# Compression MLP's second layer with a four-fold replicated activation tile and shared scratch, plus a split of the seven-product operand sums in the feed-forward slots

A Trainium2 kernel in Tile, reviewed for correctness before it was run.

## The reference

~~~python
import numpy as np
import jax, jax.numpy as jnp
from jax import lax
D_MODEL = 1024
BATCH = 1
SEQ = 256
DEPTH = 1
HEAD_DIM = 64
ROT_DIM = HEAD_DIM // 4
ROPE_THETA = 500000.0
NORM_EPS = 1e-6
NSA_HEADS = 8
NSA_KV_GROUPS = 2
NSA_GROUP_SIZE = NSA_HEADS // NSA_KV_GROUPS
CMP_BLOCK = 32
CMP_STRIDE = 16
SEL_BLOCK = 64
SEL_TOPN = 16
WINDOW = 512
NSA_Q_CHUNK = 32
MOBA_HEADS = 8
MOBA_BLOCK = 256
MOBA_TOPK = 3
MOBA_Q_CHUNK = 16
D_FF = 4 * D_MODEL
NSA_WIDTH = NSA_HEADS * HEAD_DIM
KV_WIDTH = NSA_KV_GROUPS * HEAD_DIM
MOBA_WIDTH = MOBA_HEADS * HEAD_DIM
OFF_KV = NSA_WIDTH
OFF_GN = OFF_KV + 6 * KV_WIDTH
OFF_M = OFF_GN + 3 * NSA_HEADS
OFF_GM = OFF_M + 3 * MOBA_WIDTH
IN_WIDTH = OFF_GM + 2 * D_MODEL
kernel_name = "hybrid_nsa_moba_gated_block"
def rmsnorm(x, g):
    xf = x.astype(jnp.float32)
    y = xf * lax.rsqrt(jnp.mean(xf * xf, axis=-1, keepdims=True) + NORM_EPS)
    return (y * g.astype(jnp.float32)).astype(x.dtype)
def rope_tables(seq):
    inv = ROPE_THETA ** (-jnp.arange(0, ROT_DIM, 2, dtype=jnp.float32) / ROT_DIM)
    ang = jnp.arange(seq, dtype=jnp.float32)[:, None] * inv[None, :]
    return jnp.cos(ang), jnp.sin(ang)
def partial_rope(x, cos, sin):
    half = ROT_DIM // 2
    x1 = x[..., :half].astype(jnp.float32)
    x2 = x[..., half:ROT_DIM].astype(jnp.float32)
    c = cos[:, None, :]
    s = sin[:, None, :]
    rot = jnp.concatenate([x1 * c - x2 * s, x1 * s + x2 * c], axis=-1).astype(x.dtype)
    return jnp.concatenate([rot, x[..., ROT_DIM:]], axis=-1)
def masked_softmax(s, mask):
    s = jnp.where(mask, s.astype(jnp.float32), -jnp.inf)
    m = jnp.max(s, axis=-1, keepdims=True)
    m = jnp.where(jnp.isfinite(m), m, 0.0)
    p = jnp.where(mask, jnp.exp(s - m), 0.0)
    return p / jnp.maximum(jnp.sum(p, axis=-1, keepdims=True), 1e-30)
def compress_blocks(k, pe, w1, w2):
    b, seq, g, d = k.shape
    n_cmp = (seq - CMP_BLOCK) // CMP_STRIDE + 1
    idx = jnp.arange(n_cmp)[:, None] * CMP_STRIDE + jnp.arange(CMP_BLOCK)[None, :]
    kb = k[:, idx] + pe[None, None, :, None, :]
    kb = jnp.transpose(kb, (0, 3, 1, 2, 4)).reshape(b, g, n_cmp, CMP_BLOCK * d)
    return jax.nn.gelu(kb @ w1) @ w2
def cmp_to_sel_overlap(n_cmp, n_blk):
    i = np.arange(n_cmp)[:, None]
    j = np.arange(n_blk)[None, :]
    start = i * CMP_STRIDE
    end = start + CMP_BLOCK - 1
    return ((end >= j * SEL_BLOCK) & (start <= j * SEL_BLOCK + SEL_BLOCK - 1)).astype(np.float32)
def nsa_attention(q, q_rot, kc, vc, ks, vs, kw, vw, gates):
    b, g, r, seq, d = q.shape
    n_cmp = kc.shape[2]
    n_blk = seq // SEL_BLOCK
    n_top = min(SEL_TOPN, n_blk)
    scale = d ** -0.5
    qc_n = NSA_Q_CHUNK
    overlap = jnp.asarray(cmp_to_sel_overlap(n_cmp, n_blk))
    ks_blk = ks.reshape(b, g, n_blk, SEL_BLOCK, d)
    vs_blk = vs.reshape(b, g, n_blk, SEL_BLOCK, d)
    kw_pad = jnp.pad(kw, ((0, 0), (0, 0), (WINDOW, 0), (0, 0)))
    vw_pad = jnp.pad(vw, ((0, 0), (0, 0), (WINDOW, 0), (0, 0)))
    cmp_end = jnp.arange(n_cmp) * CMP_STRIDE + CMP_BLOCK - 1
    blk_ids = jnp.arange(n_blk)
    bi = jnp.arange(b)[:, None, None, None]
    gi = jnp.arange(g)[None, :, None, None]
    def chunk(c):
        t0 = c * qc_n
        t = t0 + jnp.arange(qc_n)
        qq = lax.dynamic_slice_in_dim(q, t0, qc_n, axis=3)
        qr = lax.dynamic_slice_in_dim(q_rot, t0, qc_n, axis=3)
        gc = lax.dynamic_slice_in_dim(gates, t0, qc_n, axis=3)
        s_cmp = jnp.einsum('bgrqd,bgnd->bgrqn', qq, kc) * scale
        p_cmp = masked_softmax(s_cmp, cmp_end[None, :] <= t[:, None])
        o_cmp = jnp.einsum('bgrqn,bgnd->bgrqd', p_cmp.astype(vc.dtype), vc)
        imp = jnp.einsum('bgrqn,nj->bgqj', p_cmp, overlap)
        cur = t // SEL_BLOCK
        jj = blk_ids[None, :]
        forced = (jj == 0) | (jj == cur[:, None]) | (jj == cur[:, None] - 1)
        imp = jnp.where(forced, jnp.inf, imp)
        imp = jnp.where(jj <= cur[:, None], imp, -jnp.inf)
        _, top_i = lax.top_k(imp, n_top)
        ksel = ks_blk[bi, gi, top_i]
        vsel = vs_blk[bi, gi, top_i]
        s_sel = jnp.einsum('bgrqd,bgqnld->bgrqnl', qr, ksel) * scale
        kpos = top_i[..., None] * SEL_BLOCK + jnp.arange(SEL_BLOCK)
        m_sel = kpos <= t[:, None, None]
        p_sel = masked_softmax(s_sel.reshape(b, g, r, qc_n, -1),
                               m_sel[:, :, None].reshape(b, g, 1, qc_n, -1))
        o_sel = jnp.einsum('bgrqm,bgqmd->bgrqd', p_sel.astype(vs.dtype),
                           vsel.reshape(b, g, qc_n, -1, d))
        kwin = lax.dynamic_slice_in_dim(kw_pad, t0, WINDOW + qc_n, axis=2)
        vwin = lax.dynamic_slice_in_dim(vw_pad, t0, WINDOW + qc_n, axis=2)
        wpos = t0 - WINDOW + jnp.arange(WINDOW + qc_n)
        m_win = ((wpos[None, :] <= t[:, None]) & (wpos[None, :] > t[:, None] - WINDOW)
                 & (wpos[None, :] >= 0))
        s_win = jnp.einsum('bgrqd,bgkd->bgrqk', qr, kwin) * scale
        p_win = masked_softmax(s_win, m_win)
        o_win = jnp.einsum('bgrqk,bgkd->bgrqd', p_win.astype(vw.dtype), vwin)
        return gc[..., 0:1] * o_cmp + gc[..., 1:2] * o_sel + gc[..., 2:3] * o_win
    out = lax.map(chunk, jnp.arange(seq // qc_n))
    return jnp.transpose(out, (1, 0, 4, 2, 3, 5)).reshape(b, seq, g * r * d)
def moba_attention(q, k, v):
    b, h, seq, d = q.shape
    n_blk = -(-seq // MOBA_BLOCK)
    pad = n_blk * MOBA_BLOCK - seq
    scale = d ** -0.5
    qc_n = MOBA_Q_CHUNK
    kp = jnp.pad(k, ((0, 0), (0, 0), (0, pad), (0, 0)))
    vp = jnp.pad(v, ((0, 0), (0, 0), (0, pad), (0, 0)))
    k_blk = kp.reshape(b, h, n_blk, MOBA_BLOCK, d)
    v_blk = vp.reshape(b, h, n_blk, MOBA_BLOCK, d)
    k_mean = jnp.mean(k_blk.astype(jnp.float32), axis=3).astype(k.dtype)
    n_top = min(MOBA_TOPK, n_blk)
    blk_ids = jnp.arange(n_blk)
    bi = jnp.arange(b)[:, None, None, None]
    hi = jnp.arange(h)[None, :, None, None]
    def chunk(c):
        t0 = c * qc_n
        t = t0 + jnp.arange(qc_n)
        qq = lax.dynamic_slice_in_dim(q, t0, qc_n, axis=2)
        own = t0 // MOBA_BLOCK
        gate = jnp.einsum('bhqd,bhnd->bhqn', qq, k_mean).astype(jnp.float32)
        gate = jnp.where(blk_ids < own, gate, -jnp.inf)
        top_s, top_i = lax.top_k(gate, n_top)
        valid = top_s > -jnp.inf
        kg = k_blk[bi, hi, top_i]
        vg = v_blk[bi, hi, top_i]
        s_past = jnp.einsum('bhqd,bhqkld->bhqkl', qq, kg).reshape(b, h, qc_n, -1) * scale
        m_past = jnp.broadcast_to(valid[..., None], (b, h, qc_n, n_top, MOBA_BLOCK)).reshape(b, h, qc_n, -1)
        k_own = lax.dynamic_slice_in_dim(kp, own * MOBA_BLOCK, MOBA_BLOCK, axis=2)
        v_own = lax.dynamic_slice_in_dim(vp, own * MOBA_BLOCK, MOBA_BLOCK, axis=2)
        s_own = jnp.einsum('bhqd,bhld->bhql', qq, k_own) * scale
        m_own = (own * MOBA_BLOCK + jnp.arange(MOBA_BLOCK))[None, :] <= t[:, None]
        s = jnp.concatenate([s_past, s_own], axis=-1)
        m = jnp.concatenate([m_past, jnp.broadcast_to(m_own, (b, h, qc_n, MOBA_BLOCK))], axis=-1)
        p = masked_softmax(s, m).astype(v.dtype)
        n_past = n_top * MOBA_BLOCK
        return (jnp.einsum('bhqm,bhqmd->bhqd', p[..., :n_past], vg.reshape(b, h, qc_n, -1, d))
                + jnp.einsum('bhql,bhld->bhqd', p[..., n_past:], v_own))
    out = lax.map(chunk, jnp.arange(seq // qc_n))
    return jnp.transpose(out, (1, 0, 3, 2, 4)).reshape(b, seq, h * d)
def setup_inputs(seed: int = 0) -> dict:
    key = jax.random.key(seed)
    ks = jax.random.split(key, 17)
    f32 = jnp.float32
    def nrm(k, shape, fan_in):
        return jax.random.normal(k, shape, f32) * (fan_in ** -0.5)
    def gain(k, shape):
        return 1.0 + 0.01 * jax.random.normal(k, shape, f32)
    L = DEPTH
    return {
        "x": jax.random.normal(ks[0], (BATCH, SEQ, D_MODEL), f32),
        "norm1_g": gain(ks[1], (L, D_MODEL)),
        "w_in": nrm(ks[2], (L, D_MODEL, IN_WIDTH), D_MODEL),
        "cmp_pe_k": 0.02 * jax.random.normal(ks[3], (L, CMP_BLOCK, HEAD_DIM), f32),
        "cmp_pe_v": 0.02 * jax.random.normal(ks[4], (L, CMP_BLOCK, HEAD_DIM), f32),
        "cmp_k_w1": nrm(ks[5], (L, CMP_BLOCK * HEAD_DIM, HEAD_DIM), CMP_BLOCK * HEAD_DIM),
        "cmp_k_w2": nrm(ks[6], (L, HEAD_DIM, HEAD_DIM), HEAD_DIM),
        "cmp_v_w1": nrm(ks[7], (L, CMP_BLOCK * HEAD_DIM, HEAD_DIM), CMP_BLOCK * HEAD_DIM),
        "cmp_v_w2": nrm(ks[8], (L, HEAD_DIM, HEAD_DIM), HEAD_DIM),
        "w_up_nsa": nrm(ks[9], (L, NSA_WIDTH, D_MODEL), NSA_WIDTH),
        "w_up_moba": nrm(ks[10], (L, MOBA_WIDTH, D_MODEL), MOBA_WIDTH),
        "w_out": nrm(ks[11], (L, D_MODEL, D_MODEL), D_MODEL),
        "norm2_g": gain(ks[12], (L, D_MODEL)),
        "w_ff1": nrm(ks[13], (L, D_MODEL, D_FF), D_MODEL),
        "w_ff2": nrm(ks[14], (L, D_FF, D_MODEL), D_FF),
        "norm_f_g": gain(ks[15], (D_MODEL,)),
    }
def reference(x, norm1_g, w_in, cmp_pe_k, cmp_pe_v, cmp_k_w1, cmp_k_w2, cmp_v_w1, cmp_v_w2,
              w_up_nsa, w_up_moba, w_out, norm2_g, w_ff1, w_ff2, norm_f_g):
    b, seq, _ = x.shape
    cos, sin = rope_tables(seq)
    G, R, d = NSA_KV_GROUPS, NSA_GROUP_SIZE, HEAD_DIM
    for layer in range(DEPTH):
        h = rmsnorm(x, norm1_g[layer])
        proj = h @ w_in[layer]
        q_n = proj[..., :OFF_KV]
        kv_n = proj[..., OFF_KV:OFF_GN]
        g_n = proj[..., OFF_GN:OFF_M]
        qkv_m = proj[..., OFF_M:OFF_GM]
        g_m = proj[..., OFF_GM:]
        q = q_n.reshape(b, seq, NSA_HEADS, d)
        q_r = partial_rope(q, cos, sin)
        kv = kv_n.reshape(b, seq, 6, G, d)
        k_c, v_c, k_s, v_s, k_w, v_w = (kv[:, :, i] for i in range(6))
        k_s = partial_rope(k_s, cos, sin)
        k_w = partial_rope(k_w, cos, sin)
        kc = compress_blocks(k_c, cmp_pe_k[layer], cmp_k_w1[layer], cmp_k_w2[layer])
        vc = compress_blocks(v_c, cmp_pe_v[layer], cmp_v_w1[layer], cmp_v_w2[layer])
        to_q = lambda t: jnp.transpose(t.reshape(b, seq, G, R, d), (0, 2, 3, 1, 4))
        to_kv = lambda t: jnp.transpose(t, (0, 2, 1, 3))
        gates = jnp.transpose(
            jax.nn.sigmoid(g_n.astype(jnp.float32)).reshape(b, seq, G, R, 3),
            (0, 2, 3, 1, 4)).astype(x.dtype)
        y_nsa = nsa_attention(to_q(q), to_q(q_r), kc, vc, to_kv(k_s), to_kv(v_s),
                              to_kv(k_w), to_kv(v_w), gates)
        qkv = qkv_m.reshape(b, seq, 3, MOBA_HEADS, d)
        qm = partial_rope(qkv[:, :, 0], cos, sin)
        km = partial_rope(qkv[:, :, 1], cos, sin)
        vm = qkv[:, :, 2]
        y_moba = moba_attention(to_kv(qm), to_kv(km), to_kv(vm))
        gm = jax.nn.sigmoid(g_m.astype(jnp.float32)).astype(x.dtype)
        g_nsa = gm[..., :D_MODEL]
        g_moba = gm[..., D_MODEL:]
        mixed = g_nsa * (y_nsa @ w_up_nsa[layer]) + g_moba * (y_moba @ w_up_moba[layer])
        x = x + mixed @ w_out[layer]
        h2 = rmsnorm(x, norm2_g[layer])
        u = jax.nn.relu(h2 @ w_ff1[layer])
        x = x + (u * u) @ w_ff2[layer]
    return rmsnorm(x, norm_f_g)
_drawn_inputs = setup_inputs
def setup_inputs(seed=0):
    import zlib
    import numpy as np
    out = dict(_drawn_inputs(seed))
    spreads = {}
    factors = {'norm1_g': 8.0, 'cmp_pe_k': 24.138, 'cmp_pe_v': 64.0, 'norm2_g': 32.715, 'norm_f_g': 32.15}
    for name, (base, spread) in spreads.items():
        noise = np.random.default_rng([zlib.crc32(name.encode()), seed]).standard_normal(out[name].shape)
        drawn = base * np.exp(spread * noise) if base else spread * noise
        out[name] = __import__('jax').numpy.asarray(drawn.astype(out[name].dtype))
    for name, factor in factors.items():
        out[name] = (out[name] * factor).astype(out[name].dtype)
    return out
~~~

## The kernel before

This version passed the check below.

Parts that the change does not touch are left out, as marked.

~~~python
from contextlib import ExitStack
import concourse.bass as bass
import concourse.tile as tile
from concourse import mybir
from concourse._compat import with_exitstack
from concourse.masks import make_identity
F32 = mybir.dt.float32
F32R = mybir.dt.float32r
AF = mybir.ActivationFunctionType
ALU = mybir.AluOpType
AX = mybir.AxisListType.X
NEG = -3.0e38
NWARM = 14
EPS = 1e-6
NCMP = 15
NSEVEN = 14
CHUNKS = (
    [(s, i, n) for i in range(2) for s, n in (("kva", 1536), ("kvb", 1632))]
    + [(s, i, 2048) for s in ("q", "qm", "km", "vm") for i in range(2)]
    + [("gm", i, 2048) for i in range(8)]
    + [("upn", i, 2048) for i in range(2)]
    + [("upm", i, 2048) for i in range(2)]
# ... lines 23 to 27 left out
NCH = len(CHUNKS)
C_Q, C_QM, C_KM, C_VM, C_GM, C_UPN, C_UPM, C_WOUT, C_FF = (
    4, 6, 8, 10, 12, 20, 22, 24, 28)
K_MASK, K_COS, K_SIN, K_CMP, K_BDK, K_BDV, K_N = 0, 128, 160, 192, 222, 252, 380
S_PE, S_W2, S_N = 0, 32, 160
@with_exitstack
def hybrid_layer(ctx: ExitStack, tc: tile.TileContext, gxd, xr, w, w1c, small, const, gf, out):
    nc = tc.nc
    act, dve, pool, pe = nc.scalar, nc.vector, nc.gpsimd, nc.tensor
    PS = bass.MemoryType.PSUM
    wp = ctx.enter_context(tc.tile_pool(name="wp", bufs=3))
    cp = ctx.enter_context(tc.tile_pool(name="cp", bufs=1))
    ps = ctx.enter_context(tc.tile_pool(name="ps", bufs=1, space=PS))
    at_stack = ExitStack()
    ap_ = at_stack.enter_context(tc.tile_pool(name="att", bufs=1))
    early_stack = ExitStack()
    ps_e = early_stack.enter_context(tc.tile_pool(name="ps_e", bufs=1, space=PS))
    ctx.enter_context(tc.manual_schedule())
    def bank(tag, name):
        return ps.tile([128, 512], F32, name=name, tag=tag)
# ... lines 48 to 57 left out
    def s_tile(x):
        if "s" not in pools:
            early_stack.close()
            pools["s"] = at_stack.enter_context(tc.tile_pool(name="ps_s", bufs=1, space=PS))
        return pools["s"].tile([128, 2, 512], F32, name="S" + "ab"[x])
    raw, hi, lo = {}, {}, {}
    def raw_tile(c):
        raw[c] = wp.tile([128, 2048], F32, name="raw", bufs=4)
# ... lines 66 to 74 left out
    def split(c, part, parts=2, which=""):
# ... lines 76 to 78 left out
        if c not in hi:
            hi[c] = wp.tile([128, 2048], F32R, name="whi")
            lo[c] = wp.tile([128, 2048], F32R, name="wlo")
# ... lines 82 to 87 left out
    ident = cp.tile([128, 128], F32, name="ident")
    mhalf = cp.tile([128, 4], F32, name="mhalf")
    ones = cp.tile([128, 2], F32, name="ones")
    sm = cp.tile([128, S_N], F32, name="sm")
    kc_ = cp.tile([128, K_N], F32, name="kc")
    kE = ap_.tile([128, 2, 16, 32], F32, name="kE")
    raw1 = ap_.tile([128, 64], F32, name="raw1")
    gsum = ap_.tile([128, 32], F32, name="gsum")
    bdk = ap_.tile([128, 32], F32, name="bdk")
    w1 = ap_.tile([128, 2, 16, 64], F32, name="w1", tag="w1")
    xsq = ap_.tile([128, 8, 256], F32, name="xsq", tag="early")
    gx = cp.tile([128, 16 + 2048], F32, name="gx")
# ... lines 100 to 138 left out
    pe_sb = sm[:, S_PE:S_PE + 32].rearrange("p (s l) -> p s l", s=2)
    w2 = sm[:, S_W2:S_W2 + 128]
    cmask = kc_[:, K_MASK:K_MASK + 128]
    cos = kc_[:, K_COS:K_COS + 32].rearrange("p (t d) -> p t d", t=2)
    sin = kc_[:, K_SIN:K_SIN + 32].rearrange("p (t d) -> p t d", t=2)
    cmpm = kc_[:, K_CMP:K_CMP + 30].rearrange("p (t i) -> p t i", t=2)
    def act_tiles(name):
        return [cp.tile([128, 2048 + e], F32R, name=name + n, tag="act" + n.upper())
# ... lines 147 to 151 left out
    for kt in range(8):
        act.activation(hTh[:, kt, :], xT[:, kt, :], AF.Copy, scale=g1[:, kt:kt + 1])
        if kt == 0:
            hi[0] = wp.tile([128, 2048], F32R, name="whi")
            lo[0] = wp.tile([128, 2048], F32R, name="wlo")
            dve.tensor_copy(hi[0][:, 0:384], raw[0][:, 0:384])
            split(0, 0, 4, "l")
        dve.scalar_tensor_tensor(hTl[:, kt, :], xT[:, kt, :], g1[:, kt:kt + 1],
                                 hTh[:, kt, :].bitcast(F32), op0=ALU.mult, op1=ALU.subtract)
        if kt:
            split(kt // 4 * 2, kt % 4, 4)
        if kt < 4:
            split(1, kt, 4)
    stat = cp.tile([128, 8], F32, name="stat")
    rstd = cp.tile([128, 2], F32, name="rstd")
    rstd8 = cp.tile([128, 2], F32, name="rstd8")
# ... lines 168 to 170 left out
    def row_sums(a, b, n):
        dve.tensor_tensor(xsq[:, a:a + n], xsq[:, a:a + n], xsq[:, b:b + n], op=ALU.add)
    def row_norm():
        tp = tp_tile()
        for t in range(2):
            mm(tp[:, 2 * t:2 * t + 2], xsq[:, 0, t * 128:(t + 1) * 128], ones, True, True)
        dve.tensor_scalar(stat[:, 0:2], tp[:, 0:4:2], 1.0 / 1024, EPS, op0=ALU.mult, op1=ALU.add)
        pool.tensor_tensor(rstd, stat[:, 0:2], mhalf[:, 0:2], op=ALU.pow)
    ev = []
    def at(pos, f, *a):
        ev.append((pos, f, a))
    def run_slot(mms):
        n = len(mms)
        es = sorted(ev, key=lambda e: e[0])
        ev.clear()
        j = 0
# ... lines 187 to 196 left out
    def tok(v, turned=False):
        return v.rearrange("p (m b a) -> p m a b" if turned else "p (m a b) -> p m a b",
                           a=2, b=128)
    def mm(o, l, r, start, stop):
        if len(r.shape) > len(o.shape):
            o = o.rearrange("p (b a) -> p b a", a=2)
        pe.matmul(o, l, r, start=start, stop=stop, skip_group_check=True)
    def mm3(o, lh, ll, rh, rl, first, last):
        return [lambda: mm(o, lh, rh, first, False),
                lambda: mm(o, lh, rl, False, False),
                lambda: mm(o, ll, rh, False, last)]
    def mm3_halves(o, lh, ll, rh, rl, first, last):
        r = mm3(o, lh, ll, rh, rl, first, last)[:int(first)]
        return r + [m for x in range(2)
                    for m in mm3(o[:, 256 * x:256 * x + 256], lh, ll,
                                 *(v[:, 128 * x:128 * x + 128] for v in (rh, rl)),
                                 first, last)[int(first):]]
    def xstat(c, n, accs, kts, ks=range(4), x=None, last=7):
        r = []
        xh, xl = x or (hTh, hTl)
        h, l = hi[c], lo[c]
        order = [(t, k) for t in range(2) for k in ks]
        if c < 6 or c == C_WOUT:
            order.sort(key=lambda e: e[1])
        for t, k in order:
            kt = kts[k]
            if True:
                lh, ll = (a[:, kt, t * 128:(t + 1) * 128] for a in (xh, xl))
                r += mm3(accs[t][:, :n], lh, ll, paired(h[:, k * n:(k + 1) * n]),
                         paired(l[:, k * n:(k + 1) * n]), kt == 0, kt == last)
        return r
    def wstat(o, c, off, nk, ncol, ah, al, ks=None, first=0, last=None):
        r = []
        last = nk - 1 if last is None else last
        for k in (range(nk) if ks is None else ks):
            a = k * ncol + off
            r += mm3(o, hi[c][:, a:a + 128], lo[c][:, a:a + 128], paired(ah[:, k, :]),
# ... lines 234 to 254 left out
    kva = ap_.tile([128, 2, 128], F32, name="kva")
    kcd = ap_.tile([128, 2, 4, 2, 64], F32, name="kcd")
    kvb = ap_.tile([128, 2, 408], F32, name="kvb")
    vm = ap_.tile([128, 2, 512], F32, name="vm")
    tm = {"kva": kva, "kvb": kvb, "vm": vm}
    def evac_twice(t, acc):
        act.activation(kcd[:, t], acc[:, 0:256].rearrange("p (a d) -> p a d", a=4)[:, :, None, :]
                       .to_broadcast([128, 4, 2, 64]), AF.Copy, scale=rstd[:, t:t + 1])
    def q_scale():
        act.activation(rstd8, rstd, AF.Copy, scale=0.125)
# ... lines 265 to 270 left out
    def rope(z, nh):
        v = z.rearrange("p t (h d) -> p t h d", d=64)
        b = lambda a: a[:, :, None, :].to_broadcast([128, 2, nh, a.shape[-1]])
        tb = ap_.tile([128, 2, 8, 16], F32, name="rope")[:, :, :nh, :]
        for o, i in ((0, 8), (8, 0)):
            dve.tensor_tensor(tb[:, :, :, o:o + 8], v[:, :, :, i:i + 8], b(sin[:, :, o:o + 8]),
                              op=ALU.mult)
        dve.tensor_tensor(v[:, :, :, 0:16], v[:, :, :, 0:16], b(cos), op=ALU.mult)
        dve.tensor_tensor(v[:, :, :, 0:16], v[:, :, :, 0:16], tb, op=ALU.add)
    def transp_heads(src, dst, *parts):
        turn_heads(src, *parts)
# ... lines 282 to 287 left out
                    pe.transpose(tp[:, j * 256 + t * 128:j * 256 + t * 128 + 128],
                                 src[:, t, (2 * i + j) * 128:(2 * i + j + 1) * 128], ident)
    def turned_evac(dst, *parts):
        for i, tp in zip(parts, U["turned"]):
            heads_evac(tp.rearrange("p (a q) -> p a q", a=2), dst, i)
    def heads_evac(v, dst, i):
        ps = slice(2 * i, 2 * i + 2)
        if not isinstance(dst, tuple):
            if i == 0:
                act.activation(dst[:, ps, :], v, AF.Copy)
            else:
                dve.tensor_copy(dst[:, ps, :], v)
            return
        split_evac(v, tuple(d[:, ps, :] for d in dst))
    def split_evac(v, dst):
        h, l = dst
        act.activation(h, v, AF.Copy)
        dve.tensor_tensor(l, v, h.bitcast(F32), op=ALU.subtract)
    def qk_tiles(name, n):
        return tuple(ap_.tile([128, n, 256], F32R, name=name + x) for x in "hl")
    def transp_k(src, dst):
        tp = tp_tile()
        for t in range(2):
            pe.transpose(tp[:, t * 128:(t + 1) * 128], src[:, t, :], ident)
        split_evac(tp[:, None, 0:256], dst)
    bdv = [ap_.tile([128, 4, 128], F32R, name="bdv" + x) for x in "hl"]
    bdv_sum = xsq[:, 0:2].rearrange("p a (g d) -> p (a g) d", d=128)
    gl = ap_.tile([128, 4, 30], F32, name="gl")
    gates = (ap_.tile([128, 56], F32, name="gates")[:, 0:48]
             .rearrange("p (b q t h) -> p b q t h", b=3, q=4, t=2))
    U = {}
    def cmp_gather():
        tps = [tp_tile() for _ in range(2)]
        for s, tp in enumerate(tps):
            for g in range(2):
                for t in range(2):
                    pe.transpose(tp[:, g * 256 + t * 128:g * 256 + t * 128 + 128],
                                 kcd[:, t, 2 * s + g].rearrange("p a d -> p (a d)"), ident)
            U["kc", s] = tp
    def gather_evac(s):
        tp = U["kc", s]
        for l2 in range(2):
            p0 = l2 * 64
            v = tp[p0:p0 + 64, l2:]
            v = bass.AP(tensor=v.tensor, offset=v.offset,
                        ap=[list(v.ap[0]), [256, 2], [2, 16], [16, 15]])
            o = kE[p0:p0 + 64, s, :, 0:30].rearrange("p l (g i) -> p g l i", g=2)
            dve.tensor_tensor(
                o, v, pe_sb[p0:p0 + 64, s, None, :, None].to_broadcast([64, 2, 16, 15]),
                op=ALU.add)
    def cmp_mlp1():
        tp = tp_tile()
        for l in range(16):
            for s in range(2):
                g = 64 * s + 32 * (l % 2)
                mm(tp[g:g + 32, 0:64], kE[:, s, l, :], w1[:, s, l, :], l < 2, l >= 14)
        act.activation(raw1, tp[:, 0:64], AF.Copy)
    def cmp_sum():
        tp = tp_tile()
        for s in range(2):
            r = slice(s * 64, (s + 1) * 64)
            mm(tp[r, 0:30], raw1[r, :], gsum[r, 0:30], True, True)
        act.activation(gl[:, 0], tp[:, 0:30], AF.Copy)
        dve.tensor_tensor(gl[:, 1], gl[:, 0], gl[:, 0], op=ALU.mult)
        dve.tensor_scalar(gl[:, 1], gl[:, 1], 0.044715, 1.0, op0=ALU.mult, op1=ALU.add)
        dve.tensor_tensor(gl[:, 1], gl[:, 1], gl[:, 0], op=ALU.mult)
        act.activation(gl[:, 2], gl[:, 1], AF.Tanh, scale=0.7978845608028654)
        dve.scalar_tensor_tensor(gl[:, 3], gl[:, 2], 1.0, gl[:, 0], op0=ALU.add, op1=ALU.mult)
    def cmp_mlp2():
        tk = tp_tile()
        mm(tk[:, 0:30], w2[0:64, :], gl[0:64, 3, :], True, True)
        groups = [slice(g * 32, g * 32 + 30) for g in range(4)]
        for r in groups:
            mm(tk[r, 128:256], gl[64:128, 3, :], w2[64:128, :], True, True)
        dve.tensor_tensor(bdk[:, 0:30], tk[:, 0:30], kc_[:, K_BDK:K_BDK + 30], op=ALU.mult)
        for g, r in enumerate(groups):
            dve.tensor_tensor(bdv_sum[r, g, :], tk[r, 128:256], kc_[r, K_BDV:K_BDV + 128],
                              op=ALU.mult)
    def bdv_high():
        act.activation(bdv[0], bdv_sum, AF.Copy)
    def bdv_low():
        dve.tensor_tensor(bdv[1], bdv_sum, bdv[0].bitcast(F32), op=ALU.subtract)
    def gate_evac():
        for t in range(2):
            g = kvb[:, t, 384:408].rearrange("p (b q h) -> p b q h", b=3, q=4)
            act.activation(gates[:, :, :, t, :], g, AF.Tanh, scale=0.5)
        f = gates.rearrange("p b q t h -> p (b q t h)")
        dve.tensor_scalar(f, f, 1.0, 0.5, op0=ALU.add, op1=ALU.mult)
    qT = ap_.tile([128, 4, 256], F32, name="qT", tag="qT")
    qrT, qmT, kmT = (qk_tiles(n, 4) for n in ("qr", "qm", "km"))
    kswT = qk_tiles("ksw", 2)
    pcs = ap_.tile([128, 2, 4, 32], F32, name="pcs")
    pool.memset(pcs[:, :, :, 30:32], 0.0)
    st4 = (ap_.tile([128, 112], F32, name="st4")[:, 0:64]
           .rearrange("p (a b h) -> p a b h", a=4, h=2))
    def cmp_scores():
        tp = ps_e.tile([128, 512], F32, name="kvbacc0")
        for p in range(4):
            mm(tp[32 * p:32 * p + 32, 0:256], bdk, qT[:, p, :], True, True)
        act.activation(kva.rearrange("p t d -> p (t d)"), tp[:, 0:256], AF.Copy)
    def cmp_softmax():
        tp = ps_e.tile([128, 512], F32, name="kvbacc1")
# ... lines 390 to 392 left out
        s4 = s4.rearrange("p b (h i) -> p b h i", h=2)
        s = (pcs.rearrange("p t q x -> p (t q) x")[:, :, 0:30]
             .rearrange("p b (h i) -> p b h i", h=2))
        for t in range(2):
            b = slice(4 * t, 4 * t + 4)
            dve.tensor_tensor(s[:, b], s4[:, b],
                              cmpm[:, t, None, None, :].to_broadcast([128, 4, 2, NCMP]), op=ALU.add)
        each = lambda a: st4[:, a, :, :, None].to_broadcast([128, 8, 2, NCMP])
        dve.tensor_reduce(st4[:, 0], s, op=ALU.max, axis=AX)
        dve.tensor_scalar(st4[:, 0], st4[:, 0], -1.0e30, None, op0=ALU.max)
        dve.tensor_tensor(s, s, each(0), op=ALU.subtract)
        act.activation(s, s, AF.Exp)
        dve.tensor_reduce(st4[:, 1], s, op=ALU.add, axis=AX)
        dve.tensor_scalar(st4[:, 1], st4[:, 1], 1.0e-30, None, op0=ALU.max)
        dve.reciprocal(st4[:, 2], st4[:, 1])
        a, b = (st4[:, i].rearrange("p (t q) h -> p t q h", t=2) for i in (3, 2))
        dve.tensor_tensor(a, b, gates[:, 0].rearrange("p q t h -> p t q h"), op=ALU.mult)
        dve.tensor_tensor(s, s, each(3), op=ALU.mult)
    def cmp_probs_t():
        tp = tp_tile()
        for t in range(2):
            pe.transpose(tp[:, t * 128:(t + 1) * 128],
                         pcs[:, t].rearrange("p q x -> p (q x)"), ident)
        U["pcT"] = ap_.tile([128, 4, 256], F32R, name="pcT", tag="qT")[:, 0:2]
        split_evac(tp[:, 0:256], (U["pcT"][:, 0], U["pcT"][:, 1]))
    yTh, yTl = {}, {}
    def y_tiles(m, **kw):
        for y, x in ((yTh, "h"), (yTl, "l")):
            y[m] = ap_.tile([128, 4, 256], F32R, name=f"yT{x}{m}", **kw)
    y_tiles("n")
    PAIRS = [[("n", p, 1), ("n", p, 2)] for p in range(4)] + [
        [("m", p, 0), ("m", p + 1, 0)] for p in (0, 2)]
    def s_views(d, t):
        S = U[d]["S"][1 - t]
        n = 128 + 128 * t
        return S[:, :, 0:2 * n].rearrange("p j (x k) -> p j x k", x=2)
    def d_scores(d):
        U[d] = {"S": [s_tile(x) for x in range(2)], "P": ap_.tile([128, 4, 384], F32, name="P"),
                "st": ap_.tile([128, 4, 8], F32, name="ust", bufs=2)}
        rows = [slice(j * 64, (j + 1) * 64) for j in range(2)]
        kind, p, _ = PAIRS[d][0]
        if kind == "n":
            for t, n in ((1, 256), (0, 128)):
                S = s_views(d, t)
                for i, (a, b_) in enumerate(((0, 0), (0, 1), (1, 0))):
                    for j, r in enumerate(rows):
                        mm(S[:, j], qrT[a][r, p, t * 128:(t + 1) * 128], kswT[b_][r, :, 0:n],
                           i == 0, i == 2)
            return
        for x in range(2):
            for i, (a, b_) in enumerate(((0, 0), (0, 1), (1, 0))):
                for t, n in ((1, 256), (0, 128)):
                    for j, r in enumerate(rows):
                        mm(s_views(d, t)[:, j, x], qmT[a][r, p + x, t * 128:(t + 1) * 128],
                           kmT[b_][r, p + x, 0:n], i == 0, i == 2)
    def d_max(d):
        st = U[d]["st"]
        for t in (1, 0):
            S = s_views(d, t)
            v = S[:, :, :, 128 * t:128 * t + 128]
            dve.tensor_tensor(v, v, cmask[:, None, None, :].to_broadcast([128, 2, 2, 128]),
                              op=ALU.add)
            o = st[:, 1, 4 * t:4 * t + 4].rearrange("p (x j) -> p j x", x=2)
            dve.tensor_reduce(o, S, op=ALU.max, axis=AX, negate=True)
    def d_exp(d, t):
        S, st, P = s_views(d, t), U[d]["st"], U[d]["P"]
# ... lines 459 to 464 left out
    def d_norm(d):
        st, P = U[d]["st"], U[d]["P"]
        dve.tensor_scalar(st[:, 2], st[:, 2], 1.0e-30, None, op0=ALU.max)
        dve.reciprocal(st[:, 3], st[:, 2])
        kind, p, _ = PAIRS[d][0]
        if kind == "n":
            v = st[:, 3].rearrange("p (t x h) -> p x t h", t=2, x=2)
            dve.tensor_tensor(v, v, gates[:, 1:3, p], op=ALU.mult)
        for t, a, c in ((0, 0, 128), (1, 128, 384)):
            v = P[:, :, a:c]
            dve.tensor_tensor(v, v, st[:, 3, 4 * t:4 * t + 4, None].to_broadcast([128, 4, c - a]),
                              op=ALU.mult)
    def d_turn(d):
        S, P = U[d]["S"], U[d]["P"]
        U[d]["PT"] = ap_.tile([128, 4, 384], F32, name="PT")
        for t, cs in ((1, (128, 256)), (0, (0,))):
            T = s_views(d, t)
# ... lines 482 to 495 left out
    def d_cmp(d):
        kind, p, _ = PAIRS[d][0]
        if kind == "n":
            for m in mm3(U["y"][:, p % 2], bdv[0][:, p], bdv[1][:, p], U["pcT"][:, 0],
                         U["pcT"][:, 1], True, False):
                m()
    def d_pv(d):
        PT = U[d]["PT"]
        for x, (kind, p, b) in enumerate(PAIRS[d]):
            y = U["y"][:, p % 2]
            for t, n0 in ((0, 0), (1, 128)):
                for j in range(2):
# ... lines 508 to 511 left out
                    rhs = PT[:, 2 * x + j, 0:256] if t == 0 else PT[:, 2 * x + j, 256:384]
                    mm(y[j * 64:(j + 1) * 64, n0:256], v, rhs,
                       t == 0 and kind == "m", t == 1 and (kind == "m" or b == 2))
    def d_yevac(d):
# ... lines 516 to 521 left out
        act.activation(h, y, AF.Copy)
        dve.tensor_tensor(l, y, h.bitcast(F32), op=ALU.subtract)
    def unit_events(s):
        d = (s - 9) // 2
# ... lines 526 to 548 left out
    second = [ps_e.tile([128, 512], F32, name=f"kvbacc{t}") for t in range(2)]
# ... lines 550 to 588 left out
    for sec, c0 in groups:
        if sec in ("q", "qm", "km"):
            tm[sec] = ap_.tile([128, 2, 512], F32, name="qtm", bufs=2)
        if sec == "q":
            accs = [ps_e.tile([128, 512], F32, name=f"{sec}acc{t}") for t in range(2)]
        else:
            accs = [acc_tile(), acc_tile()]
        for i in range(2):
# ... lines 597 to 646 left out
            run_slot(xstat(c, n, accs, range(4 * i, 4 * i + 4)))
    def two_blocks(c, ah, al, late=8, whole=None):
        if late < 8:
            outs = [acc_tile()[:, 0:256] for _ in range(2)]
# ... lines 651 to 661 left out
    sgs = [ap_.tile([128, 2, 1024], F32, name="sga", tag="early")]
    def gm_tanh(g, t, acc):
        if g == 2 and t == 0:
            sgs.append(ap_.tile([128, 2, 1024], F32, name="sgb", tag="w1"))
# ... lines 666 to 687 left out
    def upn_evac(i, t, acc):
        v = up_views(i, t)[0]
        dve.scalar_tensor_tensor(v, v, 1.0, acc, op0=ALU.add, op1=ALU.mult)
    def upm_evac(i, t, acc):
        va, vb = up_views(i, t)
        dve.scalar_tensor_tensor(vb, vb, 1.0, acc, op0=ALU.add, op1=ALU.mult)
        dve.tensor_tensor(va, va, vb, op=ALU.add)
    def mix_turn(i):
        T = U["mix", i] = s_tile(i)
# ... lines 697 to 709 left out
    def mix_low(i, x):
        T, h, l = mix_views(i, x)
        dve.scalar_tensor_tensor(l, T, 0.5, h.bitcast(F32), op0=ALU.mult, op1=ALU.subtract)
    for sec, c0, kind, evac in (("upn", C_UPN, "n", upn_evac), ("upm", C_UPM, "m", upm_evac)):
        for i in range(2):
# ... lines 715 to 734 left out
    FB = {}
    xg = gx[:, 16:].rearrange("p (t d) -> p t d", t=2)
    def open_ff():
        at_stack.close()
        FB["p"] = ctx.enter_context(tc.tile_pool(name="ff", bufs=1))
        FB["o"] = ctx.enter_context(tc.tile_pool(name="ps_o", bufs=1, space=PS))
        p = FB["p"]
        p.tile([128, 96], F32, name="gap")
        FB["h2h"] = p.tile([128, 8, 256], F32R, name="h2h")
        FB["h2l"] = p.tile([128, 8, 256], F32R, name="h2l")
        p.tile([128, 16], F32, name="gap2")
        FB["gfb"] = p.tile([128, 1024], F32, name="gfb")
        FB["x1"] = p.tile([128, 2, 1024], F32, name="x1")
        FB["scr"] = p.tile([128, 1024], F32, name="fscr")
        FB["fst"] = p.tile([128, 64], F32, name="fst")
    def gamma_rows(j):
        r = slice(32 * j, 32 * j + 32)
        pool.dma_start(FB["gfb"][r], gf[None, :].to_broadcast([32, 1024]))
    def x1_add(h, t, acc):
        x, v = (a[:, t, 512 * h:512 * h + 512] for a in (xg, FB["x1"]))
        for s in (slice(0, 256), slice(256, 512)) if h and t else (slice(0, 512),):
            dve.tensor_tensor(v[:, s], x[:, s], acc[:, s], op=ALU.add)
    def x1_turn(h):
        for k2 in (2 * h, 2 * h + 1):
            T = U["x1T", k2] = o_bank(k2).rearrange("p (m q) -> p m q", m=2)
# ... lines 760 to 767 left out
    def h2_low(h):
        for k in range(4 * h, 4 * h + 4):
            dve.scalar_tensor_tensor(FB["h2l"][:, k, :], U["x1T", k // 2][:, k % 2],
                                     g2[:, k:k + 1], FB["h2h"][:, k, :].bitcast(F32),
                                     op0=ALU.mult, op1=ALU.subtract)
    def lo_late(pos, c):
        for k in range(2):
            at(pos, split, c + 2, k, 2, "l")
        at(pos + 0.01, load, c + 6)
    def o_bank(k):
        return FB["o"].tile([128, 512], F32, name=f"o{k}")
# ... lines 779 to 812 left out
    A = {}
    def squares(i, outs, whole):
        r = FB["p"].tile([128, 2, 256], F32, name="ur", bufs=2)
        aq = FB["p"].tile([128, 8, 128], F32, name="aq", bufs=2)
        A[i] = [aq]
        if whole is None:
            for m in range(2):
                act.activation(r[:, m], outs[m], AF.Relu)
        else:
            act.activation(r.rearrange("p a q -> p (a q)"), whole, AF.Relu)
        act.activation(aq[:, 0:4].rearrange("p (m a) b -> p m a b", a=2),
                       tok(r.rearrange("p m q -> p (m q)"), True), AF.Square)
    def act_parts(i, which):
        a, b = (1, 8) if i < NSEVEN else (0, 4)
        aq = A[i][0]
        if which == "h":
            if i == 0:
                FB["p"].tile([128, 64], F32, name="gap3")
            if i == 15:
                A[i] += [FB["p"].tile([128, 4, 128], F32R, name=n + "z", tag=n, bufs=2)
                         for n in ("sh", "sl")]
            else:
                A[i] += [FB["p"].tile([128, 7, 128], F32R, name=n, bufs=2) for n in ("ah", "al")]
            act.activation(A[i][1][:, 0:b - a], aq[:, a:b], AF.Copy)
        else:
            dve.tensor_tensor(A[i][2][:, 0:b - a], aq[:, a:b], A[i][1][:, 0:b - a].bitcast(F32),
                              op=ALU.subtract)
    def rstd2():
        fst = FB["fst"]
        for t in range(2):
            act.activation(FB["scr"], FB["x1"][:, t, :], AF.Square, accum_out=fst[:, t:t + 1])
        dve.tensor_scalar(fst[:, 2:4], fst[:, 0:2], 1.0 / 1024, EPS, op0=ALU.mult, op1=ALU.add)
        dve.reciprocal(fst[:, 4:6], fst[:, 2:4])
        dve.tensor_scalar(fst[:, 6:7], fst[:, 5:6], 1.0 / 32, None, op0=ALU.mult)
    W, singles = {}, {}
    def seven(c):
        return c < NCH and CHUNKS[c][0] == "ff2" and CHUNKS[c][1] < NSEVEN
    def sums(c):
        b = raw[c].rearrange("p (b n) -> p b n", b=4)
        T = W[c]
        aq = A[CHUNKS[c][1]][0]
        dve.tensor_tensor(T[:, 0], b[:, 1], b[:, 0], op=ALU.add)
        dve.tensor_tensor(aq[:, 4:6], aq[:, 1:3], aq[:, 0, None, :].to_broadcast([128, 2, 128]),
                          op=ALU.subtract)
        dve.tensor_tensor(T[:, 2], b[:, 3], T[:, 0], op=ALU.add)
        dve.tensor_tensor(aq[:, 6], aq[:, 1], aq[:, 5], op=ALU.add)
        dve.tensor_tensor(T[:, 3], b[:, 2], T[:, 2], op=ALU.add)
        dve.tensor_tensor(aq[:, 7], aq[:, 3], aq[:, 6], op=ALU.subtract)
    def wt_tile(shape, dtype, name, i):
        if i % 3 == 2:
            return cp.tile(shape, dtype, name=name + "c", tag="actH")
        return FB["p"].tile(shape, dtype, name=name, tag="wt", bufs=2)
    def sum_load(i):
        if i < NSEVEN:
            T = W[C_FF + 3 + 2 * i] = wt_tile([128, 4, 512], F32, "wt", i)
            pool.dma_start(T[:, 1], w["ff2"][i, :, 1536:2048])
            pool.dma_start(T[:, 1], w["ff2"][i, :, 0:512], accum_op=ALU.add)
    def w_singles(c, which):
        v = raw[c][:, 512:2048]
        if which == "h":
            singles[c] = [FB["p"].tile([128, 1536], F32R, name=n, tag=n, bufs=2)
                          for n in ("sh", "sl")]
            act.activation(singles[c][0], v, AF.Copy)
        else:
            dve.tensor_tensor(singles[c][1], v, singles[c][0].bitcast(F32), op=ALU.subtract)
    def w_parts(c, which):
        v = W[c].rearrange("p b n -> p (b n)")
        if which == "h":
            hi[c] = wp.tile([128, 2048], F32R, name="whi")
            lo[c] = wp.tile([128, 2048], F32R, name="wlo")
            act.activation(hi[c], v, AF.Copy)
        else:
            dve.tensor_tensor(lo[c], v, hi[c].bitcast(F32), op=ALU.subtract)
    SEVEN = (("1", 0, 0), ("7", 3, 4), ("5", 4, 3), ("6", 5, 5), ("2", 2, 1), ("3", 6, 2),
             ("4", 1, 6))
    P = {}
# ... lines 889 to 900 left out
    def combine(step):
# ... lines 902 to 904 left out
        def into(t, s, y):
            dve.scalar_tensor_tensor(x1[:, t, s], y, fst[:, 4 + t:5 + t], x1[:, t, s],
                                     op0=ALU.mult, op1=ALU.add)
        if step == 0:
            act.activation(u, P["6"], AF.Copy)
            into(1, lo_, P["1"])
            dve.tensor_tensor(u, P["1"], u, op=ALU.subtract)
        elif step == 1:
            dve.scalar_tensor_tensor(v, u, -1.0, P["5"], op0=ALU.mult, op1=ALU.subtract)
            dve.tensor_tensor(u, u, P["7"], op=ALU.add)
            into(0, lo_, u)
        else:
            into(1, hi_, v)
            dve.tensor_tensor(v, v, P["7"], op=ALU.subtract)
            into(0, hi_, v)
    PARTS = {0: [(0, 0, 512), (0, 512, 512)], 1: [(1, 0, 512), (1, 512, 512)]}
    LAST = [(1, 512, 256), (1, 768, 256)]
# ... lines 922 to 935 left out
    def slot_events(c):
        if seven(c + 2):
            if c + 2 == C_FF + 3:
                at(0.1, w_singles, c + 2, "h")
                at(0.12, sums, c + 2)
                at(0.15, w_parts, c + 2, "h")
                at(0.2, w_singles, c + 2, "l")
                at(0.3, load, c + 6)
                at(0.35, w_parts, c + 2, "l")
                at(0.36, sum_load, 3)
            else:
                at(0.01, w_parts, c + 2, "h")
                at(0.1, w_parts, c + 2, "l")
                at(0.11, sum_load, CHUNKS[c + 2][1] + 3)
                at(0.4, act_parts, CHUNKS[c + 2][1], "h")
                at(0.6, act_parts, CHUNKS[c + 2][1], "l")
        elif c + 2 < NCH - 1:
            if c == C_FF + 2:
                at(0.03, act_parts, 0, "h")
                at(0.07, act_parts, 0, "l")
            if c < C_FF + 2:
                if c == C_FF:
                    at(0.05, split, c + 2, 0, 2, "h")
                    at(0.06, split, c + 2, 0, 2, "l")
                    at(0.3, split, c + 2, 1, 2, "h")
                    at(0.31, split, c + 2, 1, 2, "l")
                else:
                    at(0.05, split, c + 2, 0, 1, "h")
                    at(0.46, split, c + 2, 0, 1, "l")
                at(0.51, load, c + 6)
            else:
                if seven(c + 3):
                    at(0.05, w_singles, c + 3, "h")
                    at(0.06, sums, c + 3)
                    at(0.3, w_singles, c + 3, "l")
                    at(0.31, load, c + 6)
                at(0.08, split, c + 2, 0, 1, "h")
                at(0.46, split, c + 2, 0, 1, "l")
                at(0.51, load, c + 6 + seven(c + 3))
        if c == NCH - 4:
            hi[c + 3], lo[c + 3] = (wt_tile([128, 2048], F32R, n, i)
                                    for n, i in (("whz", 14), ("wlz", 15)))
            at(0.55, split, c + 3, 0, 1)
        if c == NCH - 5:
            at(0.75, act_parts, 14, "h")
            at(0.76, act_parts, 14, "l")
    fst, x1, scr = None, None, None
    for i in range(3):
        sum_load(i)
    for c in range(C_FF, NCH - 2):
        sec, i, _ = CHUNKS[c]
        if c == C_FF:
            at(0.01, x1_add, 1, 1, accs[1])
            at(0.2, x1_turn, 1)
            at(0.21, h2_high, 1)
            at(0.22, h2_low, 1)
        slot_events(c)
        for f, a in prev:
            at(0.02, f, *a)
        prev = []
        if sec == "ff1":
# ... lines 997 to 1024 left out
    def final_a(p, j):
# ... lines 1026 to 1029 left out
        if p == LAST[1]:
            act.activation(scr[:, s], y, AF.Square, scale=fst[:, 6:7], accum_out=last_sum)
            return
        dve.scalar_tensor_tensor(x, y, fst[:, 4 + t:5 + t], x1[:, t, s], op0=ALU.mult,
                                 op1=ALU.add)
        if p == LAST[0]:
            dve.tensor_tensor_reduce(scr[:, s], x, x, 1.0 / 1024, 0.0, ALU.mult, ALU.add,
                                     st[:, j:j + 1])
            two_sums(1)
        else:
            act.activation(scr[:, s], x, AF.Square, scale=1.0 / 32, accum_out=st[:, j:j + 1])
        dve.tensor_tensor(xg[:, t, s], x, FB["gfb"][:, s], op=ALU.mult)
    def two_sums(t):
        st = fst[:, 8 + 6 * t:14 + 6 * t]
        dve.scalar_tensor_tensor(st[:, 3:4], st[:, 0:1], EPS, st[:, 1:2], op0=ALU.add,
                                 op1=ALU.add)
    def final_pow(t):
        st = fst[:, 8 + 6 * t:14 + 6 * t]
# ... lines 1048 to 1050 left out
        else:
            pool.tensor_tensor(st[:, 4:5], st[:, 3:4], mhalf[:, 0:1], op=ALU.pow)
    def final_b(t, parts):
        st = fst[:, 8 + 6 * t:14 + 6 * t]
        rows = out[t * 128:(t + 1) * 128, :]
        for a, b, eng in parts:
# ... lines 1057 to 1059 left out
            elif t and a >= 768:
                dve.scalar_tensor_tensor(v, ops[LAST[1]][:, 0:256], st[:, 4:5], v, op0=ALU.mult,
                                         op1=ALU.mult)
            else:
                dve.tensor_scalar(v, v, st[:, 4:5], None, op0=ALU.mult)
            (nc.scalar if eng and t else nc.sync).dma_start(rows[:, a:b], v)
    def last_gamma():
        act.activation(xg[:, 1, 768:1024], FB["gfb"][:, 768:1024], AF.Copy, scale=fst[:, 5:6])
        act.activation(fst[:, 7:8], fst[:, 3:4], AF.Sqrt)
    def first_part():
        dve.scalar_tensor_tensor(ops[LAST[1]][:, 0:256], x1[:, 1, 768:1024], fst[:, 3:4],
                                 whole[:, 256:512], op0=ALU.mult, op1=ALU.add)
    last_sum = o_bank(0)[:, 0:1]
    at(0.0, last_gamma)
# ... lines 1074 to 1087 left out
def _blocks(a, rows, cols):
    R, C = a.shape
# ... lines 1090 to 1095 left out
def _layout(np, inp):
# ... lines 1097 to 1128 left out
    cols = [np.asarray(inp[n])[0].reshape(16, 128).T for n in ("cmp_pe_k", "cmp_pe_v")]
    w2 = np.concatenate([np.asarray(inp[n])[0] for n in ("cmp_k_w2", "cmp_v_w2")], 0)
    cols += [w2, w2]
    small = np.concatenate(cols, 1)
    t = np.arange(256)
    inv = (500000.0 ** (-np.arange(0, 16, 2) / 16.0)).astype(f)
    ang = (t.astype(f)[:, None] * inv[None, :]).astype(np.float64)
    cos, sin = np.cos(ang).astype(f), np.sin(ang).astype(f)
    rows = lambda a: a.reshape(2, 128, -1).transpose(1, 0, 2).reshape(128, -1)
    r = np.arange(128)
    con = np.zeros((128, K_N), f)
    con[:, K_MASK:K_MASK + 128] = np.where(r[None, :] <= r[:, None], 0.0, NEG)
    con[:, K_COS:K_COS + 32] = rows(np.concatenate([cos, cos], 1))
    con[:, K_SIN:K_SIN + 32] = rows(np.concatenate([-sin, sin], 1))
    end = np.arange(NCMP) * 16 + 31
    con[:, K_CMP:K_CMP + 30] = rows(np.where(end[None, :] <= t[:, None], 0.0, NEG).astype(f))
    con[:, K_BDK:K_BDK + 30] = 0.5 * (r[:, None] // 64 == np.arange(30)[None, :] // 15)
    con[:, K_BDV:K_BDV + 128] = 0.5 * (r[:, None] % 32 // 15 == r[None, :] // 64)
# ... lines 1147 to 1149 left out
def kernel(**inputs):
# ... lines 1151 to 1156 left out
    def ext(name, a):
        arrays[f"in_{name}_dram"] = a
        return nc.dram_tensor(f"in_{name}_dram", a.shape, F32, kind="ExternalInput").ap()
    aps = {k: ext(k, v) for k, v in w.items()}
    args = [ext("gx", gx), ext("xr", xr), aps, ext("w1", w1), ext("small", small), ext("const", con), ext("gf", gf)]
    out = nc.dram_tensor("out_0_dram", (256, 1024), F32, kind="ExternalOutput").ap()
# ... lines 1163 to 1167 left out
~~~

## The change

The second compression matmul for the value half used to be four 30-column matmuls, one per 32-partition group. The change writes the gelu result four times side by side in a zero-padded `[128, 4, 32]` tile, so one 128-column matmul fills all four groups. The gelu intermediates move into `pcs`, which is idle until the compressed softmax. In the feed-forward part, `sums` is cut into two events so that other VectorE work can run between its halves.

~~~diff
--- before.py
+++ after.py
@@ -311,9 +311,10 @@
             pe.transpose(tp[:, t * 128:(t + 1) * 128], src[:, t, :], ident)
         split_evac(tp[:, None, 0:256], dst)
     bdv = [ap_.tile([128, 4, 128], F32R, name="bdv" + x) for x in "hl"]
     bdv_sum = xsq[:, 0:2].rearrange("p a (g d) -> p (a g) d", d=128)
-    gl = ap_.tile([128, 4, 30], F32, name="gl")
+    gl4 = ap_.tile([128, 4, 32], F32, name="gl4")
+    pool.memset(gl4[:, :, 30:32], 0.0)
     gates = (ap_.tile([128, 56], F32, name="gates")[:, 0:48]
              .rearrange("p (b q t h) -> p b q t h", b=3, q=4, t=2))
     U = {}
     def cmp_gather():
@@ -346,20 +347,21 @@
         tp = tp_tile()
         for s in range(2):
             r = slice(s * 64, (s + 1) * 64)
             mm(tp[r, 0:30], raw1[r, :], gsum[r, 0:30], True, True)
+        gl = pcs[:, 0, 0:3, 0:30]
         act.activation(gl[:, 0], tp[:, 0:30], AF.Copy)
         dve.tensor_tensor(gl[:, 1], gl[:, 0], gl[:, 0], op=ALU.mult)
         dve.tensor_scalar(gl[:, 1], gl[:, 1], 0.044715, 1.0, op0=ALU.mult, op1=ALU.add)
         dve.tensor_tensor(gl[:, 1], gl[:, 1], gl[:, 0], op=ALU.mult)
         act.activation(gl[:, 2], gl[:, 1], AF.Tanh, scale=0.7978845608028654)
-        dve.scalar_tensor_tensor(gl[:, 3], gl[:, 2], 1.0, gl[:, 0], op0=ALU.add, op1=ALU.mult)
+        each = lambda i: gl[:, i, None, :].to_broadcast([128, 4, 30])
+        dve.scalar_tensor_tensor(gl4[:, :, 0:30], each(2), 1.0, each(0), op0=ALU.add, op1=ALU.mult)
     def cmp_mlp2():
         tk = tp_tile()
-        mm(tk[:, 0:30], w2[0:64, :], gl[0:64, 3, :], True, True)
+        mm(tk[:, 0:30], w2[0:64, :], gl4[0:64, 0, 0:30], True, True)
         groups = [slice(g * 32, g * 32 + 30) for g in range(4)]
-        for r in groups:
-            mm(tk[r, 128:256], gl[64:128, 3, :], w2[64:128, :], True, True)
+        mm(tk[:, 128:256], gl4[64:128].rearrange("p g i -> p (g i)"), w2[64:128, :], True, True)
         dve.tensor_tensor(bdk[:, 0:30], tk[:, 0:30], kc_[:, K_BDK:K_BDK + 30], op=ALU.mult)
         for g, r in enumerate(groups):
             dve.tensor_tensor(bdv_sum[r, g, :], tk[r, 128:256], kc_[r, K_BDV:K_BDV + 128],
                               op=ALU.mult)
@@ -846,19 +848,21 @@
         dve.tensor_scalar(fst[:, 6:7], fst[:, 5:6], 1.0 / 32, None, op0=ALU.mult)
     W, singles = {}, {}
     def seven(c):
         return c < NCH and CHUNKS[c][0] == "ff2" and CHUNKS[c][1] < NSEVEN
-    def sums(c):
+    def sums(c, part=3):
         b = raw[c].rearrange("p (b n) -> p b n", b=4)
         T = W[c]
         aq = A[CHUNKS[c][1]][0]
-        dve.tensor_tensor(T[:, 0], b[:, 1], b[:, 0], op=ALU.add)
-        dve.tensor_tensor(aq[:, 4:6], aq[:, 1:3], aq[:, 0, None, :].to_broadcast([128, 2, 128]),
-                          op=ALU.subtract)
-        dve.tensor_tensor(T[:, 2], b[:, 3], T[:, 0], op=ALU.add)
-        dve.tensor_tensor(aq[:, 6], aq[:, 1], aq[:, 5], op=ALU.add)
-        dve.tensor_tensor(T[:, 3], b[:, 2], T[:, 2], op=ALU.add)
-        dve.tensor_tensor(aq[:, 7], aq[:, 3], aq[:, 6], op=ALU.subtract)
+        if part & 1:
+            dve.tensor_tensor(T[:, 0], b[:, 1], b[:, 0], op=ALU.add)
+            dve.tensor_tensor(aq[:, 4:6], aq[:, 1:3], aq[:, 0, None, :].to_broadcast([128, 2, 128]),
+                              op=ALU.subtract)
+        if part & 2:
+            dve.tensor_tensor(T[:, 2], b[:, 3], T[:, 0], op=ALU.add)
+            dve.tensor_tensor(aq[:, 6], aq[:, 1], aq[:, 5], op=ALU.add)
+            dve.tensor_tensor(T[:, 3], b[:, 2], T[:, 2], op=ALU.add)
+            dve.tensor_tensor(aq[:, 7], aq[:, 3], aq[:, 6], op=ALU.subtract)
     def wt_tile(shape, dtype, name, i):
         if i % 3 == 2:
             return cp.tile(shape, dtype, name=name + "c", tag="actH")
         return FB["p"].tile(shape, dtype, name=name, tag="wt", bufs=2)
@@ -965,9 +969,10 @@
                 at(0.51, load, c + 6)
             else:
                 if seven(c + 3):
                     at(0.05, w_singles, c + 3, "h")
-                    at(0.06, sums, c + 3)
+                    at(0.06, sums, c + 3, 1)
+                    at(0.075, sums, c + 3, 2)
                     at(0.3, w_singles, c + 3, "l")
                     at(0.31, load, c + 6)
                 at(0.08, split, c + 2, 0, 1, "h")
                 at(0.46, split, c + 2, 0, 1, "l")
~~~

## The check

The check is the build for the chip, then a run in the instruction-level simulator with its race detector on. The run must end, and the outputs must be finite and agree with the reference within bounds. The ways it can end:

A. it passes
B. a data race: two accesses to the same memory (SBUF, PSUM or DRAM) that nothing orders, a PSUM bank conflict among them
C. a semaphore race: a wait that different increments can meet, or an increment or clear that is not ordered with a wait and can change what the wait sees
D. deadlock or hang: instructions wait on each other for ever, whether the build finds the cycle, the simulator stops, or the run times out
E. NaN or inf turns up in an output or on the way
F. wrong values: finite, but they differ from the reference by more than the check allows
G. a read of memory that was never written or still holds another tile's data, or an access out of bounds
H. the build refuses the kernel: no space, an operand or instruction that the hardware rules do not allow, or a check of the builder such as low-precision accumulation
I. the chip stops the program with an error

## The review, before the run

**Scratch in `pcs`.** `gl = pcs[:, 0, 0:3, 0:30]` is written by ACT and DVE in `cmp_sum`. Its last reader is the `scalar_tensor_tensor` into `gl4`. The next user is `cmp_softmax`, which needs scores from `bdk`, and `bdk` comes from `cmp_mlp2`, which reads `gl4`. That data chain orders the two uses, and Tile also tracks the tile itself.
- `cmp_softmax` rewrites columns 0:30 of all eight (t, q) blocks before reading them, so no gelu residue survives.
- The zero columns `pcs[:, :, :, 30:32]` are not touched by `gl`, so `cmp_probs_t` still transposes zeros there.
- `pcs` is bound further down than `cmp_sum`, but the function runs only as a later event, so the closure resolves.

**`gl4` initialisation.** The matmul reads all 128 columns of `gl4[64:128]`. Columns 0:30 of each group come from the DVE write and 30:32 from `pool.memset(gl4[:, :, 30:32], 0.0)`. Together they cover 4 × 32 columns, and Tile makes PE wait for both. No NaN is read.

**Shapes.** `each(i)` is `[128, 1, 30]` broadcast to `[128, 4, 30]`, the idiom already used on `st4` and `aq`. The output has two free dims with steps 32 and 1. In the matmul, lhsT is `[64, 128]`, rhs is `w2[64:128, :]` at `[64, 128]`, and the output is `tk[:, 128:256]`. Output row 32g+i is gelu column i, the same place the old `tk[r, 128:256]` had. Rows 30 and 31 of each group get zero and are never read. The numerics are the same products.

**PSUM bits.** The second matmul starts with `True` in the bank that holds `tk[:, 0:30]`. By the Trainium skill's PSUM page, this clears bits over the written quadrants and not data. Nothing accumulates onto `tk[:, 0:30]` afterwards. The old four matmuls cleared the same four quadrants and passed.

**Row tiles: the place that deserves the least trust.** The two matmuls of `cmp_mlp2` use rows 0–63 and 64–127 with 128 output columns each, in one bank. The PSUM page records that different row tiles of one tiling mode writing one bank × quadrant can collide on silicon. The old second group used 32-column tiles, so the modes differed; now they match. `d_scores` puts its two row halves in separate banks `S[:, j]`, so the kernel has no visible precedent for this pairing. Both writes are on one engine, whose matmuls start and complete in program order, and they cover disjoint columns. A race detector that works between engines has nothing to report. The old pair already overlapped in bank and quadrant from different row groups and passed.

**Space.** `gl` was 480 bytes per partition and `gl4` is 512, so the attention pool grows by 32 bytes. The visible tiles add up to about 81,920 (`wp`) + 27,500 (`cp`) + 102,500 (`att`), or about 211,900. The usable space is about 212,992. The margin is roughly 1 KB, less the hidden tiles. The deliberate slack in `gates` (56 columns for 48) and `st4` (112 for 64) suggests that the pool is not full to the byte. The shift also moves what the `ff` pool overlays. The waits for this are all on work that is earlier in program order, so it closes no cycle.

**Split `sums`.** Part 1 (at 0.06) writes `T[:, 0]` and `aq[:, 4:6]`. Part 2 (at 0.075) reads them and writes `T[:, 2]`, `T[:, 3]`, `aq[:, 6]` and `aq[:, 7]`. Events are sorted by position, so the order holds.
- The only event that can fall between is `act_parts(0, "l")` at 0.07 in slot `C_FF + 2`. It uses `A[0]`, while `sums` there works on chunk `C_FF + 5`, which is `A[1]`.
- The readers come in the next slot: `w_parts` at 0.01 and `act_parts` at 0.4.
- The raw buffer is still read before the `load` at 0.31.
- The first chunk's call at 0.12 keeps `part=3` and does everything.

**Semaphores.** None is written by hand, and Tile derives them all. The new memset adds one Pool instruction with no input.

Chances: A 83%, B 4%, C 1%, D 2%, E 1%, F 2%, G 2%, H 4%, I 1%.

Forecast: A

## The result

The version failed with a data race.

~~~text
PsumBankConflict: PSUM bank conflict (core 0): PE WRITE(tp_520) and the earlier PE WRITE(tp_520) both use PSUM bank 3, partitions 0-31, and nothing orders them: the earlier instruction is PE instruction #209 and engine PE is only synchronized with PE instructions through #194. PSUM collision: two Tensor Engine matmuls from different row tiles (stationary operands at SBUF partitions 0 and 64, tiling mode 64x128) write the same PSUM bank quadrant (partitions 0-127 and 0-127) without ordering. The PE array runs different row tiles of one tiling mode concurrently; on trn2 this is NRT error 1004 (PSUM_COLLISION) at 4 or more fp32 columns per matmul and silently wrong sums at 1-2 columns. Order the two with a semaphore wait, or put them on different banks. (neuron-cc's scheduler fences such pairs, in a pass concourse does not run; Tile serializes the accesses to each PSUM bank.)
Prior Instruction I-521 :  PE Matmult wait:S[DVE_49]>=55 out=[dt.float32@tp_520_set:[[512, 128], [1, 30]]] in=[dt.float32@gl4_193_set:[[128, 64], [1, 30]], dt.float32@sm_75_set+32:[[160, 64], [1, 128]]] start_tensor_calc=True stop_tensor_calc=True tile_size=(64, 128) tile_position=(0, 0) 
Current Instruction I-522 :  PE Matmult out=[dt.float32@tp_520_set+128:[[512, 128], [1, 128]]] in=[dt.float32@sm_75_set+10272:[[160, 64], [1, 128]], dt.float32@gl4_193_set+8192:[[128, 64], [1, 128]]] start_tensor_calc=True stop_tensor_calc=True tile_size=(64, 128) tile_position=(64, 0)  update:S[PE_49]+=5
~~~

## The repair

A later version passed the same check. Against the failing version:

~~~diff
--- before.py
+++ after.py
@@ -354,22 +354,23 @@
         dve.tensor_scalar(gl[:, 1], gl[:, 1], 0.044715, 1.0, op0=ALU.mult, op1=ALU.add)
         dve.tensor_tensor(gl[:, 1], gl[:, 1], gl[:, 0], op=ALU.mult)
         act.activation(gl[:, 2], gl[:, 1], AF.Tanh, scale=0.7978845608028654)
         each = lambda i: gl[:, i, None, :].to_broadcast([128, 4, 30])
         dve.scalar_tensor_tensor(gl4[:, :, 0:30], each(2), 1.0, each(0), op0=ALU.add, op1=ALU.mult)
     def cmp_mlp2():
         tk = tp_tile()
         mm(tk[:, 0:30], w2[0:64, :], gl4[0:64, 0, 0:30], True, True)
         groups = [slice(g * 32, g * 32 + 30) for g in range(4)]
-        mm(tk[:, 128:256], gl4[64:128].rearrange("p g i -> p (g i)"), w2[64:128, :], True, True)
+        tv = tp_tile()
+        mm(tv[:, 0:128], gl4[64:128].rearrange("p g i -> p (g i)"), w2[64:128, :], True, True)
         dve.tensor_tensor(bdk[:, 0:30], tk[:, 0:30], kc_[:, K_BDK:K_BDK + 30], op=ALU.mult)
         for g, r in enumerate(groups):
-            dve.tensor_tensor(bdv_sum[r, g, :], tk[r, 128:256], kc_[r, K_BDV:K_BDV + 128],
+            dve.tensor_tensor(bdv_sum[r, g, :], tv[r, 0:128], kc_[r, K_BDV:K_BDV + 128],
                               op=ALU.mult)
     def bdv_high():
         act.activation(bdv[0], bdv_sum, AF.Copy)
     def bdv_low():
         dve.tensor_tensor(bdv[1], bdv_sum, bdv[0].bitcast(F32), op=ALU.subtract)
     def gate_evac():
         for t in range(2):
             g = kvb[:, t, 384:408].rearrange("p (b q h) -> p b q h", b=3, q=4)
             act.activation(gates[:, :, :, t, :], g, AF.Tanh, scale=0.5)
~~~

## Why

The fault is the pair of matmuls in `cmp_mlp2`:

- `mm(tk[:, 0:30], w2[0:64, :], gl4[0:64, 0, 0:30], True, True)`
- `mm(tk[:, 128:256], gl4[64:128].rearrange("p g i -> p (g i)"), w2[64:128, :], True, True)`

Both contract over 64 partitions. The stationary operand of the first is `w2[0:64, :]`, at partitions 0–63 with 128 columns. That of the second is `gl4[64:128]`, flattened to 128 columns, at partitions 64–127. The message prints exactly this: `tile_size=(64, 128) tile_position=(0, 0)`, then `tile_size=(64, 128) tile_position=(64, 0)`. They are two row tiles of one tiling mode, which the PE array may run at the same time.

Both outputs lie in `tk`, one `tp_tile()`, which the message places in bank 3. Each has 128 output partitions, so each covers all four quadrants. The columns, 0–29 and 128–255, are disjoint, but the conflict is judged by bank and quadrant.

Nothing orders the two. The first is PE instruction #209, and PE is synchronized with PE instructions only through #194. The second is printed without any wait. Issue order on PE does not count between row tiles of one mode. So the checker reports `PsumBankConflict` and gives both partition ranges as 0–127.

The version before had the same two row halves in the same bank and passed. Its second half was four matmuls with the 30-column stationary operand `gl[64:128, 3, :]`, written to `tk[r, 128:256]`. By operand shape those were narrower column tiles, hence another tiling mode than the first matmul's 64x128. No message prints their tile size, so this is an inference. On that reading, widening the stationary operand to 128 columns is what made the modes equal.

The repair adds `tv = tp_tile()`, writes the second product to `tv[:, 0:128]`, and reads `tv[r, 0:128]` in the `bdv_sum` loop. `tk` and `tv` are both written, in code order, before `bdk` reads `tk`, and the two `tp_tile()` calls give them separate slots. `cmp_gather` already holds two such tiles at once. With the outputs in different banks no bank × quadrant is shared, and the two matmuls may run concurrently. This removes the hazard itself and not just the report: it is one of the two remedies that the message names. The other, a semaphore wait between the two matmuls, was not run.

The repair leaves the rest of the change in place, including `gl4`, which supplies the wide stationary operand:

- the `pcs` scratch for the gelu;
- the replicated, zero-padded `gl4` with its `memset`;
- the split of `sums`.

The passing run of the repaired version clears these parts for this check.

The evidence does not settle why no wait was emitted between the two. The message says that Tile serializes the accesses to each PSUM bank, and the kernel enters `tc.manual_schedule()`. Whether that call turns the serialization off is not shown. Nor is it shown what the chip does with row tiles of two different modes in one bank, as in the version before.

## On a chip

It would probably do harm on a chip too. The Trainium skill's PSUM page records that two matmuls from different row tiles of one tiling mode, writing one bank × quadrant, raised error 1004 at four or more fp32 columns per matmul; here they write 30 and 128 columns with no wait between them. No chip run of this kernel is shown.

## The review in hindsight

The review went to the right place and cited the right rule, even noting "The old second group used 32-column tiles, so the modes differed; now they match." It then dismissed the hazard with "Both writes are on one engine, whose matmuls start and complete in program order, and they cover disjoint columns" and "A race detector that works between engines has nothing to report."

That detector's scope was assumed, not known. The cited rule is itself about two PE writes, so order on one engine and disjoint columns cannot close it. The message names two remedies, a semaphore wait and different banks.

The last support, that "The old pair already overlapped in bank and quadrant from different row groups and passed", is true but loses its force by the review's own remark on the modes. The pass of a mixed-mode pair says nothing about an equal-mode pair.

The code showed the hazard. Two 64×128 stationary operands start at partitions 0 and 64, and both outputs go to `tk`. By contrast, `cmp_sum` sends its two row halves to different quadrants with `tp[r, 0:30]`, and `d_scores` sends them to different banks with `S[:, j]`. The cause was named, but B got 4%.

## What to carry to other kernels

When matmuls are merged or widened, work out each one's row tile, tile size, output bank and output quadrants again. Two contractions over different partition halves, with stationary operands of equal tile size, must not write one PSUM bank × quadrant without a wait or an explicit drain between them, even in disjoint columns and on the one Tensor Engine. The message's remedies are separate banks or a semaphore wait. Check pairs of unequal tile size as well: the vendor sentence quoted on the PSUM page, that different row tiles cannot access one bank at the same time, makes no exception for them. A pass of the earlier shapes does not carry over once the tiling mode changes.
